# A change to a kernel

A Trainium2 kernel in raw Bass. Each change is traced through the code before it is run; then its result is given, and at the end why.

## The inputs

From the reference program:

~~~python
D_MODEL = 1024
BATCH = 1
SEQ = 256
DEPTH = 2
GRID_W = 64
CTX_LEN = 256
A_HEAD_DIM = 64
A_HEADS = D_MODEL // (2 * A_HEAD_DIM)
A_KV_HEADS = A_HEADS // 4
WINDOW = 128
A_BLOCK = WINDOW
ROPE_BASE = 10000.0
ROPE_AXIS = A_HEAD_DIM // 2
B_DV = 64
B_DK = B_DV // 2
B_HEADS = D_MODEL // (4 * B_DV)
GLA_RANK = 16
GLA_TAU = 16.0
GLA_CHUNK = 16
C_DH = 64
C_HEADS = D_MODEL // (4 * C_DH)
MLSTM_CHUNK = 64
MLSTM_CONV = 3
A_OUT = A_HEADS * A_HEAD_DIM
A_KV = A_KV_HEADS * A_HEAD_DIM
B_KW = B_HEADS * B_DK
B_VW = B_HEADS * B_DV
C_W = C_HEADS * C_DH
MIX_WIDTH = A_OUT + B_VW + C_W
IN_SPLITS = (A_OUT, A_KV, A_KV, B_KW, B_KW, B_VW, B_VW, GLA_RANK, GLA_RANK, C_W, C_W, C_W, 4 * C_HEADS, C_W)
IN_WIDTH = A_OUT + 2 * A_KV + 2 * B_KW + 2 * B_VW + 2 * GLA_RANK + 4 * C_W + 4 * C_HEADS
D_FF = 2816
FFN_RES = 0.5
N_MOD = 9
EPS = 1e-6
kernel_name = 'hybrid_headgroup_diffusion_block'
_drawn_inputs = setup_inputs
def setup_inputs(seed: int = 0) -> dict:
    key = jax.random.key(seed)
    ks = jax.random.split(key, 24)
    def nrm(k, shape, s):
        return jax.random.normal(k, shape, jnp.float32) * s
    n_l = DEPTH
    return {
        'x': nrm(ks[0], (BATCH, SEQ, D_MODEL), 1.0),
        'c': nrm(ks[1], (BATCH, D_MODEL), 1.0),
        'ctx': nrm(ks[2], (BATCH, CTX_LEN, D_MODEL), 1.0),
        'c_ctx': nrm(ks[3], (D_MODEL,), 1.0),
        'ada_w': nrm(ks[4], (n_l, D_MODEL, N_MOD * D_MODEL), D_MODEL ** -0.5),
        'ada_b': nrm(ks[5], (n_l, N_MOD * D_MODEL), 0.02),
        'norm_g': 1.0 + nrm(ks[6], (n_l, 6, D_MODEL), 0.02),
        'ffn1_wg': nrm(ks[7], (n_l, D_MODEL, D_FF), D_MODEL ** -0.5),
        'ffn1_wu': nrm(ks[8], (n_l, D_MODEL, D_FF), D_MODEL ** -0.5),
        'ffn1_wd': nrm(ks[9], (n_l, D_FF, D_MODEL), D_FF ** -0.5),
        'ffn2_wg': nrm(ks[10], (n_l, D_MODEL, D_FF), D_MODEL ** -0.5),
        'ffn2_wu': nrm(ks[11], (n_l, D_MODEL, D_FF), D_MODEL ** -0.5),
        'ffn2_wd': nrm(ks[12], (n_l, D_FF, D_MODEL), D_FF ** -0.5),
        'w_in': nrm(ks[13], (n_l, D_MODEL, IN_WIDTH), D_MODEL ** -0.5),
        'b_in': nrm(ks[14], (n_l, IN_WIDTH), 0.02),
        'w_out': nrm(ks[15], (n_l, MIX_WIDTH, D_MODEL), MIX_WIDTH ** -0.5),
        'attn_sink': nrm(ks[16], (n_l, A_HEADS), 0.5),
        'gla_w_alpha': nrm(ks[17], (n_l, 2, GLA_RANK, B_KW), GLA_RANK ** -0.5),
        'gla_b_alpha': nrm(ks[18], (n_l, 2, B_KW), 0.1),
        'gla_norm': 1.0 + nrm(ks[19], (n_l, B_VW), 0.02),
        'mlstm_conv': nrm(ks[20], (n_l, MLSTM_CONV, 2 * C_W), MLSTM_CONV ** -0.5),
        'mlstm_f_bias': jnp.linspace(3.0, 6.0, C_HEADS, dtype=jnp.float32) + nrm(ks[21], (n_l, 2, C_HEADS), 0.1),
        'mlstm_norm': 1.0 + nrm(ks[22], (n_l, C_W), 0.02),
    }
def setup_inputs(seed=0):
    import zlib
    import numpy as np
    out = dict(_drawn_inputs(seed))
    spreads = {}
    factors = {}
    for name, (base, spread) in spreads.items():
        noise = np.random.default_rng([zlib.crc32(name.encode()), seed]).standard_normal(out[name].shape)
        drawn = base * np.exp(spread * noise) if base else spread * noise
        out[name] = jnp.asarray(drawn.astype(out[name].dtype))
    for name, factor in factors.items():
        out[name] = (out[name] * factor).astype(out[name].dtype)
    return out
~~~

## The kernel

This version passes the check below. Parts that the changes do not touch are left out, as marked.

~~~python
import math
from contextlib import ExitStack
import concourse.bass as bass
from concourse import mybir
ALU = mybir.AluOpType
ACT = mybir.ActivationFunctionType
F32 = mybir.dt.float32
F32R = mybir.dt.float32r
U32 = mybir.dt.uint32
AX_X = mybir.AxisListType.X
P = 128
DM = 1024
KT = DM // P
# ... lines 14 to 36 left out
A_HEADS, A_DIM, A_GROUPS = 8, 64, 2
B_HEADS, B_DK, B_DV = 4, 32, 64
C_HEADS, C_DIM = 4, 64
RANK, TAU = 16, 16.0
FFN_RES = 0.5
# ... lines 42 to 49 left out
T_SMALL, T_GK, T_GQ, T_GV, T_K, T_V, T_Q, T_MQ, T_MK, T_GG, T_OG, T_MV = 0, 1, 2, 3, 5, 6, 7, 11, 13, 15, 17, 19
# ... lines 51 to 57 left out
GATE_ROW = 32
# ... lines 59 to 90 left out
def hybrid_block_kernel(nc, x, c, ctx_in, c_ctx, ada_w, ada_b, norm_g, ffn1_wg, ffn1_wu, ffn1_wd, ffn2_wg, ffn2_wu,
# ... lines 92 to 94 left out
    with ExitStack() as stack:
# ... lines 96 to 112 left out
        H = own("H", [P, KT, TOK])
# ... lines 114 to 125 left out
        tmp_a = [own(f"tmp_a{i}", [P, TOK]) for i in range(2)]
        tmp_b = [own(f"tmp_b{i}", [P, TOK]) for i in range(2)]
        sq_sum = tmp_b[0]
        RSTD_AT = cursor[0]
        rstd = own("rstd", [P, TOK])
        ident = own("ident", [P, P])
        ones = own("ones", [P, 1])
# ... lines 133 to 137 left out
        eps_col = own("eps_col", [P, 1])
# ... lines 139 to 146 left out
        (rows_x, rows_c, *rest) = overlay(HT_AT, HT_SIZE, [
            ("rows_x", [P, TT, DM], F32), ("rows_c", [2 * KT, P], F32),
# ... lines 149 to 151 left out
        (proj, v_tok, vm_tok, y_tok, y_att, rot, cos, sin, band, level_mask, w_alpha, sink, gate_sel, f_bias,
         att_mask, gla_cum, a_col, em_col, row_max, neg_max, row_sum, sink_exp, neg_sink, c_den, ml_s) = overlay(HT_AT, HT_SIZE, [
             ("proj", [P, N_PROJ, TOK], F32), ("v_tok", [P, TT, 3 * P], F32),
             ("vm_tok", [P, TT, C_HEADS, C_DIM + 1], F32), ("y_tok", [P, TT, DM // 2], F32),
# ... lines 156 to 162 left out
        CUM_AT = HT_AT + N_PROJ * sized([P, TOK], F32) + sum(sized(t, F32) for t in (
            [P, TT, 3 * P], [P, TT, C_HEADS, C_DIM + 1], [P, TT, DM // 2], [P, Q_TILES, TOK], [P, P], [P, LAT], [P, LAT], [P, 2, P],
# ... lines 165 to 190 left out
        bank = [stack.enter_context(nc.psum_tensor(f"bank{i}", [P, 512], F32)) for i in range(8)]
# ... lines 192 to 204 left out
        ada_summed, ada_rows, ada_turned, mod_part, mod_done, pick_ready, tables = (
            sem(n) for n in ("ada_summed", "ada_rows", "ada_turned", "mod_part", "mod_done", "pick_ready", "tables"))
        (c_loaded, x_loaded, ones_ready, eps_ready, rows_cleared, rows_loaded, c_silu, c_turned, c_ready, x_turned, x_copied,
         rows_turned, vec_ready, out_turned, out_stored, mix_cleared, mix_loaded) = (
            sem(n) for n in ("c_loaded", "x_loaded", "ones_ready", "eps_ready", "rows_cleared", "rows_loaded", "c_silu",
# ... lines 210 to 218 stand in the diff
               "gla_xk", "gla_xq", "gla_ex", "gla_k", "gla_qs", "gla_mm", "gla_put_act", "gla_put", "gla_cx",
               "gla_cqk", "gla_cmm", "gla_cput", "gla_o", "gla_ln", "gla_sqrt", "conv", "conv_part", "conv_k", "qk_ready", "gate_mm",
               "gate_row", "gate_act", "gate_turned", "gate_col", "kq_done", "xg_ready", "w_ready",
               "p_ready", "num_done", "hid_step", "ml_ln", "ml_sqrt", "y_tok_ready", "yt_turned", "yt_full", "yt_hi", "yt_ready")
        norm = {n: sem(n) for n in NORM}
        gated = {n: sem(n) for n in GATED}
        post = {n: sem(n) for n in POST}
# ... lines 226 to 255 left out
        def products(acc, wh, wl, xh, xl, first, last):
            nc.tensor.matmul(acc, wh, xh, start=first, stop=False)
# ... lines 258 to 277 left out
            return n % 2, n // 2
        ffn_w = {0: (ffn1_wg, ffn1_wu, ffn1_wd), 1: (ffn2_wg, ffn2_wu, ffn2_wd)}
        first_unit = {}
        for n, (kind, layer, _, _) in enumerate(units):
            first_unit.setdefault((kind, layer), n)
        def second_unit(layer, q):
# ... lines 284 to 289 stand in the diff
        OUT_ORDER = (4, 5, 0, 1, 2, 3, 6, 7)
        def groups(T):
            return [(0, 0), (1, 2)] + ([(2, 2)] if T == TOK else [])
        def pair_done(T, h, grp, d):
            if T == TOK:
                return 6 * h + 2 * grp + d + 1
# ... lines 296 to 298 left out
        def _(sp):
            sp.dma_start(rows_c[0:KT, :], c.rearrange("a (k p) -> (a k) p", p=P)).then_inc(c_loaded, 16)
            sp.dma_start(rows_c[KT:2 * KT, :], c_ctx.rearrange("(k p) -> k p", p=P)).then_inc(c_loaded, 16)
            sp.dma_start(ident[:], k_ident).then_inc(c_loaded, 16)
# ... lines 303 to 308 left out
            def gate_up(layer, q):
                n0 = first_unit[f"gu{q}", layer]
                src = [w[layer].rearrange("(k p) f -> p k f", p=P) for w in ffn_w[q][0:2]]
                def body(i):
                    for j in range(2):
                        s, k = (n0 + j) % 2, (n0 + j) // 2 + i
                        wait(sp, lo_ready[s], k)
                        for w in range(2):
                            sp.dma_start(raw[s][:, w * DM:(w + 1) * DM].rearrange("p (k c) -> p k c", k=KT),
# ... lines 318 to 332 left out
            for layer in range(DEPTH):
# ... lines 334 to 337 left out
                for t in range(N_PROJ):
# ... lines 339 to 342 left out
                    half = raw[s][:, t % 2 * DM:(t % 2 + 1) * DM]
# ... lines 344 to 357 left out
                def spread(x):
# ... lines 359 to 361 left out
                    sp.dma_start(g_all[d][:, 0:T], g_rows[row:row + 1, 0:T].to_broadcast([P, T])).then_inc(g_loaded[d], 16)
                att_rows = w_out[layer][0:A_HEADS * A_DIM].rearrange("(g j d) f -> g d j f", g=A_GROUPS, j=Q_TILES)
                other_rows = w_out[layer][A_HEADS * A_DIM:DM].rearrange("(k p) f -> p k f", p=P)
# ... lines 365 to 388 left out
        def _(pool):
# ... lines 390 to 422 left out
            def mixer_constants(layer):
                pool.wait_ge(post["ss_done"], 3 * layer + 1)
# ... lines 425 to 429 left out
                for dst, src in ((rot[:], k_rot), (att_mask[:, 0, P:2 * P], k_band[0]), (att_mask[:, 1, 0:P], k_band[1]), (cos[:], k_cos), (sin[:], k_sin),
# ... lines 431 to 435 left out
                                 (sink[:], attn_sink[layer:layer + 1, :].to_broadcast([P, A_HEADS])),
# ... lines 437 to 439 left out
            def gla(layer):
                m, T = mixer, width(layer, 1)
                cum_f, cum_b = gla_cum[:, 0, 0:T], gla_cum[:, 1, 0:T]
                def exponents(lev):
# ... lines 444 to 449 left out
                    nc.gpsimd.tensor_tensor(xk[:, :, 0, :], f[:, :, 0, half - 1:half].to_broadcast(shape), f[:, :, 0, :],
                                            ALU.subtract).then_inc(m["gla_xk"], 1)
                    nc.gpsimd.tensor_tensor(xk[:, :, 1, :], b[:, :, 1, 0:1].to_broadcast(shape), b[:, :, 1, :],
                                            ALU.subtract).then_inc(m["gla_xk"], 1)
                    wait(pool, m["gla_qs"], lev - 1)
                    nc.gpsimd.tensor_tensor(xq[:, :, 1, :], f[:, :, 1, :], f[:, :, 0, half - 1:half].to_broadcast(shape),
                                            ALU.subtract).then_inc(m["gla_xq"], 1)
                    nc.gpsimd.tensor_tensor(xq[:, :, 0, :], b[:, :, 0, :], b[:, :, 1, 0:1].to_broadcast(shape),
# ... lines 458 to 460 left out
                for lev in range(len(LEVELS)):
# ... lines 462 to 465 left out
                    nc.gpsimd.tensor_tensor(gla_kq[lev % 2][:, 0, 0:T], proj[:, T_GK, 0:T], gla_x[lev % 2][:, 0, 0:T],
                                            ALU.mult).then_inc(m["gla_k"], 1)
            def convolution(layer, T):
# ... lines 469 to 474 left out
                for tap in (1, 0, 2):
                    for j in range(2):
                        w = vec2[layer][:, V_CONV + 4 * tap + j:V_CONV + 4 * tap + j + 1]
                        dst, src = view(qk_conv[:, j, 0:T], T), view(proj[:, T_MQ + j, 0:T], T)
                        if tap == 1:
                            nc.gpsimd.tensor_scalar(dst, src, w, None, ALU.mult).then_inc(m["conv"], 1)
# ... lines 481 to 484 left out
                        nc.gpsimd.tensor_scalar(part, src, w, None, ALU.mult).then_inc(m["conv_part"], 1)
# ... lines 486 to 488 left out
            def shifts(layer, T):
                m, NQ = mixer, T // P
                for x in range(2 * C_HEADS):
# ... lines 492 to 494 left out
                    nc.gpsimd.tensor_tensor(xg[d][:, 0:NQ, :], band[:, 1 - d, :].unsqueeze(1).to_broadcast([P, NQ, P]),
                                            g_all[d][:, 0:T].rearrange("p (a b) -> p a b", b=P), ALU.subtract).then_inc(m["xg_ready"], 1)
            nc.gpsimd.memset(ones[:], 1.0).then_inc(ones_ready, 1)
            nc.gpsimd.memset(silu_c[:], 0.0).then_inc(eps_ready, 1)
            nc.gpsimd.memset(eps_col[:], EPS).then_inc(eps_ready, 1)
# ... lines 500 to 508 left out
            pool.wait_ge(post["ss_done"], 2)
# ... lines 510 to 512 left out
            ada_run(BESIDE[1, 0])
            mixer_constants(1)
            gla(1)
            convolution(1, LAT)
            shifts(1, LAT)
        @block.scalar
# ... lines 519 to 525 stand in the diff
                    act.wait_ge(ada_summed, SET_OF[o] + 1)
                elif summed(o):
                    act.wait_ge(ada_added, pairs_before(o + 1))
                else:
                    slot, n = quarter(o, QUARTERS - 1)
                    act.wait_ge(ada_used[slot], n + 1)
                wait(act, ada_turned, SET_OF[o])
                nc.scalar.activation(ada_row[:], (sum_acc if summed(o) else ada_acc)[:], ACT.Copy).then_inc(ada_rows, 1)
            def norm_in(layer, q, z, T):
                for k in range(KT):
                    if z == 0:
                        act.wait_ge(x_copied, k + 1)
                    else:
                        act.wait_ge(post["h_added"], KT * (z - 1) + k + 1)
                    if k == KT // 2 and z > 0:
                        split_hi(act, second_unit(layer, q))
                    wait(act, norm["sq_used"], KT * z + k - 1)
                    nc.scalar.activation(tmp_a[k % 2][:, 0:T], H[:, k, 0:T], ACT.Square).then_inc(norm["sq_ready"], 1)
                mean_root(T, norm["sq_used"], norm["rms_ready"], KT * z + KT)
# ... lines 545 to 548 left out
                for k in range(KT):
                    act.wait_ge(norm["scaled"], KT * z + k + 1)
                    for st in range(T // LAT):
                        part = tmp_b[k % 2][:, st * LAT:(st + 1) * LAT]
                        ins = nc.scalar.activation(part, part, ACT.Identity, bias=mod[layer][:, 3 * q, k, st:st + 1],
                                                   scale=mod[layer][:, 3 * q + 1, k, st:st + 1])
                    ins.then_inc(norm["moded"], 1)
                    act.wait_ge(norm["moded"], KT * z + k + 1)
                    nc.scalar.activation(u_hi[:, k, 0:T], tmp_b[k % 2][:, 0:T], ACT.Copy).then_inc(norm["uhi_ready"], 1)
            def gate_up(layer, q, g, T):
                n0 = first_unit[f"gu{q}", layer]
                def body(i):
                    if (layer, q) in BESIDE and i >= 2 and i - 2 < SUMMED and last_of_set(BESIDE[layer, q][0] + i - 2):
                        ada_row_out(BESIDE[layer, q][0] + i - 2)
                    for j in range(2):
# ... lines 564 to 568 left out
                        nc.scalar.activation(tmp_a[j][:, 0:T], bank[2 * j][:, 0:T], ACT.Silu).then_inc(gated["silu_ready"], 1)
                        act.wait_ge(gated["prod_ready"], FT * g + f + 1)
                        nc.scalar.activation(ht_hi[:, f, 0:T], tmp_b[j][:, 0:T], ACT.Copy).then_inc(gated["hthi_ready"], 1)
                steps(act, FT // 2, body)
            def post_tile(dst, z, t, b, T):
                if t >= 2:
                    act.wait_ge(post["ysq_added"], (KT - 1) * z + t - 1)
                nc.scalar.activation(tmp_a[b][:, 0:T], bank[4 + b][:, 0:T], ACT.Square).then_inc(post["ysq_ready"], 1)
                nc.scalar.activation(dst[:, t, 0:T], bank[4 + b][:, 0:T], ACT.Copy).then_inc(post["y_ready"], 1)
            def down(layer, q, z, T):
# ... lines 579 to 589 left out
                mean_root(T, post["ss_done"], post["ss_rms"], z + 1)
            def project(layer, m, T):
                n0 = first_unit["in", layer]
                for t in range(N_PROJ):
# ... lines 594 to 597 left out
                    rows = P if t != T_SMALL else GATE_ROW + 4 * C_HEADS
# ... lines 599 to 604 left out
                    nc.scalar.activation(proj[0:rows, t, 0:Tt], bank[t % 2][0:rows, 0:Tt], ACT.Identity,
                                         bias=vec2[layer][0:rows, t:t + 1]).then_inc(m["proj_ready"], 1)
                    gla_after(t, layer, m, T)
            def gla_after(t, layer, m, T):
                lev = t + 1 - FIRST_LEVEL
                if t == 2:
# ... lines 611 to 616 left out
                    nc.scalar.activation(z, z, ACT.Exp, scale=-1.0).then_inc(m["gla_act"], 1)
                    act.wait_ge(m["gate_act"], 1)
                    nc.scalar.activation(g_b[:], g_b[:], ACT.Exp, scale=-1.0).then_inc(m["gate_act"], 1)
                    act.wait_ge(m["gla_act"], 2)
                    nc.scalar.activation(z, z, ACT.Ln, bias=1.0).then_inc(m["gla_act"], 1)
                    act.wait_ge(m["gate_act"], 2)
                    nc.scalar.activation(g_b[:], g_b[:], ACT.Ln, bias=1.0).then_inc(m["gate_act"], 1)
                elif 0 <= lev < len(LEVELS):
                    act.wait_ge(m["gla_xk"], 2 * lev + 2)
                    act.wait_ge(m["gla_xq"], 2 * lev + 2)
                    nc.scalar.activation(gla_x[lev % 2][:, :, 0:T], gla_x[lev % 2][:, :, 0:T], ACT.Exp,
                                         scale=1.0 / TAU).then_inc(m["gla_ex"], 1)
# ... lines 629 to 639 left out
                elif lev == len(LEVELS):
# ... lines 641 to 643 left out
                    for d in range(2):
                        nc.scalar.activation(gla_x[0][:, d, 0:LAT], gla_cum[:, d, 0:LAT], ACT.Exp, scale=1.0 / TAU)\
                            .then_inc(m["gla_cx"], 1)
                        nc.scalar.activation(gla_x[0][:, d, LAT:TOK], gla_cum[:, d, LAT:TOK], ACT.Exp, scale=-1.0 / TAU,
                                             bias=bt_col[:, d:d + 1]).then_inc(m["gla_cx"], 1)
# ... lines 649 to 665 left out
                elif t == ROPE_AT + 2:
# ... lines 667 to 669 left out
                    nc.scalar.activation(em_col[:].rearrange("p a b -> p (a b)"), bank[GATE_BANK][:, TT * 64:2 * TT * 64], ACT.Exp,
                                         scale=-1.0).then_inc(m["gate_col"], 1)
            def mixing(layer, m, T):
# ... lines 673 to 689 left out
                def decays(x):
# ... lines 691 to 697 left out
                    for grp in range(T // LAT):
                        at = 2 * grp
                        for si in range(2):
                            nc.scalar.activation(W[at][:, si, si * P:(si + 1) * P], xg[d][:, 2 * grp + si, :], ACT.Exp,
                                                 bias=a_col[:, 2 * grp + si, r:r + 1])
                        ti = 1 - d
                        nc.scalar.activation(W[at][:, d, ti * P:(ti + 1) * P],
                                             G[:, grp * LAT + ti * P:grp * LAT + (ti + 1) * P], ACT.Exp,
                                             bias=a_col[:, 2 * grp + d, r:r + 1], scale=-1.0)
                    for j in range(2):
                        last = nc.scalar.activation(W[1][:, j, :], G[:, 0:LAT], ACT.Exp,
                                                    bias=a_col[:, 2 + j, r:r + 1], scale=-1.0)
# ... lines 710 to 712 left out
                for i in range(N):
# ... lines 714 to 719 left out
                    for g in range(A_GROUPS):
# ... lines 721 to 723 left out
                        nc.scalar.activation(probs[i % 2][:, g, 0:W], scores, ACT.Exp, bias=neg_max[:, e:e + 1],
                                             scale=A_DIM ** -0.5, accum_out=row_sum[:, e:e + 1]).then_inc(m["exp_done"], 1)
# ... lines 726 to 737 left out
                nc.scalar.activation(ml_s[:, 2, :, 0:NQ], ml_s[:, 1, :, 0:NQ], ACT.Sqrt, bias=eps_col[:], scale=1.0 / 64)\
                    .then_inc(m["ml_sqrt"], 1)
                for f in OUT_ORDER:
# ... lines 741 to 743 left out
                    else:
                        act.wait_ge(m["yt_full"], f - 3)
                        src = tmp_b[f % 2][:, 0:T]
                    nc.scalar.activation(u_hi[:, f, 0:T], src, ACT.Copy).then_inc(m["yt_hi"], 1)
            def head_norm(m, buffers, ln, root, streams):
                ln_s = buffers[2]
                for g in range(streams):
                    act.wait_ge(m[ln], 6 * g + 5)
                    nc.scalar.activation(ln_s[:, 2, 8 * g:8 * g + 8], ln_s[:, 1, 8 * g:8 * g + 8], ACT.Sqrt,
                                         bias=eps_col[:], scale=1.0 / 64).then_inc(m[root], 1)
            def project_out(layer, z, T):
# ... lines 755 to 760 left out
                mean_root(T, post["ss_done"], post["ss_rms"], z + 1)
# ... lines 762 to 767 left out
            for k in range(KT):
                act.wait_ge(x_turned, k + 1)
                nc.scalar.activation(H[:, k, :], bank[k % 4][:], ACT.Copy).then_inc(x_copied, 1)
            def vectors():
                act.wait_ge(rows_turned, 2 * DEPTH)
                for la in range(DEPTH):
                    nc.scalar.activation(vec1[la][:, 0, :], bank[4][:, la * P:la * P + MOD_TILES], ACT.Copy).then_inc(vec_ready, 1)
                    for q in range(3):
                        for kind in (1, 2):
                            at = (3 * q + kind) * KT
                            row = la * P + MOD_TILES + (2 * q + kind - 1) * KT
                            nc.scalar.activation(vec1[la][:, 1, at:at + KT], bank[4][:, row:row + KT], ACT.Copy,
                                                 scale=FFN_RES if kind == 2 and q != 1 else 1.0).then_inc(vec_ready, 1)
# ... lines 781 to 791 left out
                project_out(layer, z + 1, T)
                norm_in(layer, 2, z + 2, T)
                gate_up(layer, 1, 2 * layer + 1, T)
                down(layer, 1, z + 2, T)
            for n, (g, t) in enumerate(((0, 0), (0, 1), (1, 0))):
                act.wait_ge(out_turned, n + 1)
# ... lines 798 to 824 stand in the diff
                low(KT - 1)
            def ada_sums(o, r):
                slot, n = quarter(o, r)
                pair = pairs_before(o)
                at = ADA_SETS[SET_OF[o]].index(o)
# ... lines 830 to 833 left out
                for kk in range(2):
                    for e in range(2):
                        col = SILU_AT + SILU_STEP * (2 * r + kk) + e
                        acc, c_k = ada_sum[4 * (pair % 2) + 2 * (at % 2) + e], silu_c[:, col:col + 1]
                        if r + kk == 0:
                            ins = nc.vector.tensor_scalar(acc[:], ada_slot[slot][:, kk, :], c_k, None, ALU.mult)
                        else:
# ... lines 841 to 847 left out
                            ins = nc.vector.scalar_tensor_tensor(acc[:], ada_slot[slot][:, kk, :], c_k, acc[:], ALU.mult, ALU.add)
                        if kk + e < 2:
                            ins.then_inc(ada_part, 1)
                        else:
                            ins.then_inc(ada_used[slot], 1)
            def gate_up(layer, q, g, T):
                n0 = first_unit[f"gu{q}", layer]
                def body(i):
                    for j in range(2):
# ... lines 857 to 863 left out
                        nc.vector.tensor_tensor(tmp_b[j][:, 0:T], bank[2 * j + 1][:, 0:T], tmp_a[j][:, 0:T],
                                                ALU.mult).then_inc(gated["prod_ready"], 1)
                        dve.wait_ge(gated["hthi_ready"], FT * g + f + 1)
                        nc.vector.tensor_tensor(ht_lo[:, f, 0:T], tmp_b[j][:, 0:T], ht_hi[:, f, 0:T].bitcast(F32),
# ... lines 868 to 875 left out
            def add_squares(z, t, b, T, first):
                if t == KT - 1:
                    return
                dve.wait_ge(post["ysq_ready"], KT * z + t + 1)
                if first:
                    ins = nc.vector.tensor_copy(sq_sum[:, 0:T], tmp_a[b][:, 0:T])
                else:
                    dve.wait_ge(post["ysq_added"], (KT - 1) * z + t)
# ... lines 884 to 894 stand in the diff
                    if k + 1 < KT:
                        scale(k + 1)
                    dve.wait_ge(post["y_scaled"], KT * z + k + 1)
                    for st in range(T // LAT):
                        cols = slice(st * LAT, (st + 1) * LAT)
                        ins = nc.vector.scalar_tensor_tensor(H[:, k, cols], tmp_b[k % 2][:, cols],
                                                             mod[layer][:, 3 * q + 2, k, st:st + 1], H[:, k, cols],
                                                             ALU.mult, ALU.add)
                    ins.then_inc(post["h_added"], 1)
# ... lines 904 to 914 left out
            def mod_tables():
                dve.wait_ge(vec_ready, 8 * DEPTH)
                for la in range(DEPTH):
                    for mm in (1, 4, 7):
                        bias = vec1[la][:, 0, mm * KT:(mm + 1) * KT]
                        nc.vector.tensor_scalar(bias, bias, 1.0, None, ALU.add).then_inc(tables, 1)
# ... lines 921 to 923 left out
            def modulation(o):
                dve.wait_ge(ada_turned, SET_OF[o] + 1)
                for e, other in enumerate(ADA_SETS[SET_OF[o]]):
                    layer, b = ADA_ORDER[other]
                    at = b // 2 * KT + b % 2 * 4
                    bias, gain = (vec1[layer][:, w, at:at + 4].unsqueeze(2).to_broadcast([P, 4, 2]) for w in range(2))
                    this = mod[layer][:, b // 2, b % 2 * 4:b % 2 * 4 + 4, :]
                    new = columns(o)[:, 0:32].rearrange("p (k e) -> p k e", e=8)[:, :, 2 * e:2 * e + 2]
                    nc.vector.tensor_tensor(this, new, bias, ALU.add).then_inc(mod_part, 1)
                    dve.wait_ge(mod_part, other + 1)
                    nc.vector.tensor_tensor(this, this, gain, ALU.mult).then_inc(mod_done, 1)
            def mixing(layer, m, T):
# ... lines 936 to 940 left out
                nc.vector.tensor_scalar(neg_sink[:], sink[:], -1.0, None, ALU.mult).then_inc(m["sink_step"], 1)
# ... lines 942 to 952 left out
                def inverses(qb):
# ... lines 954 to 957 left out
                    nc.vector.reciprocal(row_sum[:, at], row_sum[:, at]).then_inc(m["den_step"], 1)
                def outputs(qb):
                    dve.wait_ge(m["den_ready"], qb + 1)
                    dve.wait_ge(m["pv_done"], Q_TILES * (qb + 1))
                    nc.vector.tensor_tensor(y_att[:, :, qb * P:(qb + 1) * P], bank[PV_BANK][:].rearrange("p (j q) -> p j q", q=P),
                                            den_inv[:].rearrange("p (j q) -> p j q", q=P), ALU.mult).then_inc(m["att_ready"], 1)
                def centred(h):
# ... lines 965 to 967 left out
                    nc.vector.tensor_scalar(ml_s[:, 3, h, 0:NQ], ml_s[:, 0, h, 0:NQ], -1.0 / 64, None, ALU.mult).then_inc(m["ml_ln"], 1)
                    dve.wait_ge(m["ml_ln"], n + 2)
                    nc.vector.tensor_tensor(y, y, ml_s[:, 3, h, 0:NQ].unsqueeze(2).to_broadcast([P, NQ, C_DIM]), ALU.add).then_inc(m["ml_ln"], 1)
                    dve.wait_ge(m["ml_ln"], n + 3)
                    nc.vector.tensor_tensor(ml_sq[:, 0:NQ, :], y, y, ALU.mult).then_inc(m["ml_ln"], 1)
# ... lines 973 to 975 left out
                def heads_done(x):
# ... lines 977 to 981 left out
                    def step(ins):
                        nonlocal n
                        n += 1
                        ins.then_inc(m["hid_step"], 1)
                        dve.wait_ge(m["hid_step"], n)
                    step(nc.vector.scalar_tensor_tensor(c_den[:, 0:NQ], den, -1.0, em_col[:, 0:NQ, 32 * d + h],
                                                        ALU.mult, ALU.max))
# ... lines 989 to 1079 left out
                def gated_out(f):
# ... lines 1081 to 1083 left out
                    nc.vector.scalar_tensor_tensor(tmp_b[f % 2][:, 0:T], bank[TURN_BANKS[f]][:, 0:T], vec2[layer][:, V_GLAN + f - 4:V_GLAN + f - 3],
                                                   proj[:, T_GG + f - 4, 0:T], ALU.mult, ALU.mult).then_inc(m["yt_full"], 1)
# ... lines 1086 to 1095 left out
                nc.vector.reciprocal(ml_s[:, 0, :, 0:NQ], ml_s[:, 2, :, 0:NQ]).then_inc(m["ml_ln"], 1)
                dve.wait_ge(m["ml_ln"], 5 * C_HEADS + 1)
                for tt in range(NQ):
                    ins = nc.vector.tensor_tensor(y_tok[:, tt, 256:512].rearrange("p (h d) -> p h d", d=C_DIM), hid[:, tt, :, :],
                                                  ml_s[:, 0, :, tt].unsqueeze(2).to_broadcast([P, C_HEADS, C_DIM]), ALU.mult)
                    if tt % 2 == 1:
                        ins.then_inc(m["y_tok_ready"], 1)
# ... lines 1103 to 1109 left out
            def rope(layer, m):
# ... lines 1111 to 1113 left out
                for b, t, n in pieces:
                    dve.wait_ge(m["rot_done"], b + 1)
                    shape = [P, n, LAT]
                    nc.vector.tensor_tensor(rope_tmp[:, 2 * b:2 * b + n, :], bank[2 + b][:, 0:n * LAT].rearrange("p (a t) -> p a t", a=n),
                                            sin[:].unsqueeze(1).to_broadcast(shape), ALU.mult).then_inc(m["rope_step"], 1)
                    nc.vector.tensor_tensor(proj[:, t:t + n, 0:LAT], proj[:, t:t + n, 0:LAT],
                                            cos[:].unsqueeze(1).to_broadcast(shape), ALU.mult).then_inc(m["rope_step"], 1)
# ... lines 1121 to 1131 left out
            def gla_after(t, layer, m, T):
                lev = t + 1 - FIRST_LEVEL
                if t == 2:
# ... lines 1135 to 1147 left out
                    for st in range(2):
# ... lines 1149 to 1151 left out
                        nc.vector.tensor_tensor_scan(gla_cum[:, 1, cols][:, ::-1], one, gla_z[:, 1, cols][:, ::-1], 0.0,
                                                     ALU.mult, ALU.add).then_inc(m["gla_cum_ready"], 1)
                    dve.wait_ge(m["gla_cum_ready"], 4)
                    nc.vector.tensor_scalar(bt_col[:, 0:1], gla_cum[:, 0, TOK - 1:TOK], 1.0 / TAU, None, ALU.mult).then_inc(m["gla_bt"], 1)
                    nc.vector.tensor_scalar(bt_col[:, 1:2], gla_cum[:, 1, LAT:LAT + 1], 1.0 / TAU, None, ALU.mult).then_inc(m["gla_bt"], 1)
                elif t == 3:
                    dve.wait_ge(m["proj_ready"], T_GQ + 1)
                    nc.vector.tensor_scalar(proj[:, T_GQ, 0:T], proj[:, T_GQ, 0:T], B_DK ** -0.5, None, ALU.mult).then_inc(m["gla_q"], 1)
                    dve.wait_ge(m["gla_q"], 1)
                elif 0 <= lev < len(LEVELS):
                    dve.wait_ge(m["gla_ex"], lev + 1)
                    wait(dve, m["gla_mm"], B_HEADS * (lev - 1))
                    nc.vector.tensor_tensor(gla_kq[lev % 2][:, 1, 0:T], proj[:, T_GQ, 0:T], gla_x[lev % 2][:, 1, 0:T],
                                            ALU.mult).then_inc(m["gla_qs"], 1)
# ... lines 1166 to 1169 left out
                elif lev == len(LEVELS):
                    dve.wait_ge(m["gla_mm"], B_HEADS * (lev - 1))
                    nc.vector.tensor_scalar(gla_kq[lev % 2][:, 1, 0:T], proj[:, T_GQ, 0:T], 2.0, None, ALU.mult).then_inc(m["gla_qs"], 1)
# ... lines 1173 to 1188 left out
            def keys_convolution(layer, m):
                dve.wait_ge(m["proj_ready"], T_MK + 2)
                dve.wait_ge(m["v_turned"], 2)
                for n, tap in enumerate((1, 0, 2)):
                    wait(dve, m["conv_k"], 2 * n)
                    for j in range(2, 4):
                        w = vec2[layer][:, V_CONV + 4 * tap + j:V_CONV + 4 * tap + j + 1]
                        dst, src = (t.rearrange("p (s t) -> p s t", t=LAT) for t in (qk_conv[:, j, :], proj[:, T_MQ + j, :]))
                        if tap == 1:
                            nc.vector.tensor_scalar(dst, src, w, None, ALU.mult).then_inc(m["conv_k"], 1)
                            continue
                        d, p = (dst[:, :, 1:LAT], src[:, :, 0:LAT - 1]) if tap == 0 else (dst[:, :, 0:LAT - 1], src[:, :, 1:LAT])
                        nc.vector.scalar_tensor_tensor(d, p, w, d, ALU.mult, ALU.add).then_inc(m["conv_k"], 1)
            def gate_rows(m, part_no):
                def scans(out_t, in_t, op0, base):
                    for part in range(2):
                        for d in range(2):
# ... lines 1206 to 1209 left out
                            first = 0.0 if part == 0 else out_t[r, end:end + 1]
# ... lines 1211 to 1213 left out
                            if op0 == ALU.mult:
                                ins = nc.vector.tensor_tensor_scan(o, one, x, first, ALU.mult, ALU.add)
                            else:
                                ins = nc.vector.tensor_tensor_scan(o, x, x, first, ALU.max, ALU.max)
                            ins.then_inc(m["gate_row"], 1)
# ... lines 1219 to 1245 left out
            def head_norm(m, buffers, ln, root, sources, ready, at):
                n = 0
                ln_c, ln_sq, ln_s = buffers
                for g, src in enumerate(sources):
                    if ready is not None:
                        dve.wait_ge(ready, g + 1)
# ... lines 1252 to 1258 left out
                    nc.vector.tensor_scalar(ln_s[:, 3, G], ln_s[:, 0, G], -1.0 / 64, None, ALU.mult).then_inc(m[ln], 1)
# ... lines 1260 to 1262 left out
                    nc.vector.tensor_tensor(ln_sq[:, G, :], ln_c[:, G, :], ln_c[:, G, :], ALU.mult).then_inc(m[ln], 1)
# ... lines 1264 to 1266 left out
                    nc.vector.reciprocal(ln_s[:, 0, G], ln_s[:, 2, G]).then_inc(m[ln], 1)
                    n += 6
                    dve.wait_ge(m[ln], n)
                    for t in range(2):
                        four = slice(8 * g + 4 * t, 8 * g + 4 * t + 4)
                        ins = nc.vector.tensor_tensor(y[:, t], ln_c[:, four, :],
                                                ln_s[:, 0, four].unsqueeze(2).to_broadcast([P, 4, 64]), ALU.mult)
                    ins.then_inc(m["y_tok_ready"], 1)
# ... lines 1275 to 1281 left out
            nc.vector.tensor_reduce(pick[:], ident[:].rearrange("p (j r) -> p r j", j=4)[:, 0:8, :], AX_X, ALU.add).then_inc(pick_ready, 1)
# ... lines 1283 to 1301 left out
        def _(pe):
# ... lines 1303 to 1306 left out
            def ada_quarter(o, r):
# ... lines 1308 to 1310 left out
                rows = 32 if len(members) == 1 else 8
# ... lines 1312 to 1314 left out
                for kk in range(2):
                    k = 2 * r + kk
                    lane, c0 = 32 * (k % 4), SILU_AT + SILU_STEP * k - 2 * at
                    last = nc.tensor.matmul(ada_acc[lane:lane + rows, :], silu_c[:, c0:c0 + rows], ada_slot[slot][:, kk, :],
# ... lines 1319 to 1344 left out
            def turn_block(o):
                members = ADA_SETS[SET_OF[o]]
                n = 2 * len(members)
                pe.wait_ge(ada_rows, SET_OF[o] + 1)
                wait(pe, mod_part, members[0])
                for t in range(4):
# ... lines 1351 to 1361 stand in the diff
                    ada_quarters(half[0], (2 * half[1], 2 * half[1] + 1))
            def gate_up(layer, q, g, z, T):
                n0 = first_unit[f"gu{q}", layer]
                def body(i):
                    for j in range(2):
# ... lines 1367 to 1371 left out
                        first = isinstance(i, int) and i + j == 0
                        turns = [(w, k) for k in range(KT) for w in range(2)] if first else \
                            [(w, k) for w in range(2) for k in range(KT)]
                        for w, k in turns:
                            if first and w == 0:
                                pe.wait_ge(norm["u_ready"], KT * z + k + 1)
                            last = products(bank[2 * j + w][:, 0:T], tile_of(w_hi[s], w * DM, k), tile_of(w_lo[s], w * DM, k),
# ... lines 1379 to 1382 left out
                            if j == 0 and i >= 2 and i - 2 < SUMMED and last_of_set(o - 2):
                                turn_block(o - 2)
                            if j == 1 and i >= 2 and i % 2 == 0 and i <= SUMMED:
                                add_partitions(o - 1)
                        late(layer, q, 2 * i + j)
# ... lines 1388 to 1397 stand in the diff
                def body(i):
                    for t in range(2):
                        wait(pe, post["y_ready"], KT * z + 2 * i + t - 1)
                        for j in range(2):
                            s = begin(n0 + 2 * t + j, i, 2)
# ... lines 1403 to 1414 left out
            def project(layer, m, z, T):
                n0 = first_unit["in", layer]
                def tile(t, k):
                    s = (n0 + t // 2) % 2
                    Tt = T if t in LAT_ONLY else TOK
                    rows = P if t != T_SMALL else GATE_ROW + 4 * C_HEADS
                    at = t % 2 * DM
                    return products(bank[t % 2][0:rows, 0:Tt], tile_of(w_hi[s], at, k)[:, 0:rows],
                                    tile_of(w_lo[s], at, k)[:, 0:rows], u_hi[:, k, 0:Tt], u_lo[:, k, 0:Tt], k == 0, k == KT - 1)
                s = begin(n0)
                for k in range(KT):
                    pe.wait_ge(norm["u_ready"], KT * z + k + 1)
                    first = tile(0, k)
                    last = tile(1, k)
                    if k == KT - 1:
                        first.then_inc(m["tile_done"], 1)
# ... lines 1431 to 1439 left out
            def gla_after(t, layer, m, z, T):
# ... lines 1441 to 1450 left out
                elif t == 5:
                    pe.wait_ge(m["proj_ready"], T_GV + 2)
                    pe.wait_ge(m["gla_z_ready"], 2)
                    for b in range(2):
                        for tt in range(2 * b, 2 * b + 2):
                            for v in range(2):
                                at = (tt % 2 * 2 + v) * P
                                last = nc.tensor.transpose(bank[6 + b][:, at:at + P], proj[:, T_GV + v, tt * P:(tt + 1) * P], ident[:])
# ... lines 1459 to 1523 left out
            def project_out(layer, m, z, T):
                n0 = first_unit["out", layer]
                pe.wait_ge(m["att_ready"], T // P)
                for u in range(KT // 2):
                    s = begin(n0 + u)
                    for t in range(2 * u, 2 * u + 2):
                        wait(pe, post["y_ready"], KT * z + t - 1)
# ... lines 1531 to 1670 left out
            nc.tensor.transpose(bank[0][:, 0:2 * KT], rows_c[:], ident[0:2 * KT, 0:2 * KT]).then_inc(c_turned, 1)
# ... lines 1672 to 1681 left out
            for la in range(DEPTH):
                for v in range(2):
                    at = (2 * v + la) * P
                    nc.tensor.transpose(bank[4][:, at:at + P], rows_v[2 * la + v][:], ident[:]).then_inc(rows_turned, 1)
# ... lines 1686 to 1705 left out
            for g in range(2):
                for cc in range(4):
                    pe.wait_ge(post["h_added"], KT * (3 * DEPTH - 1) + 4 * g + cc + 1)
                    for t in range(LAT // P):
                        ins = nc.tensor.transpose(bank[2 * t + g][:, cc * P:(cc + 1) * P], H[:, 4 * g + cc, t * P:(t + 1) * P], ident[:])
# ... lines 1711 to 1716 left out
def _constants():
    import numpy as np
    ident = np.eye(P, dtype=np.float32)
# ... lines 1720 to 1730 left out
    rows, cols = (tok // 64).astype(np.float32), (tok % 64).astype(np.float32)
# ... lines 1732 to 1764 left out
~~~

## The check

Each version is built for the chip and then run in the instruction-level simulator with its race detector on. The run must end, and the outputs must be finite and agree with the reference within bounds. A version can fail by a data race, a semaphore race, a deadlock, NaN or inf, wrong values, a read of memory that it has not written, or a refusal by the build. The simulator fills memory that was never written with NaN and refuses most reads of bytes that still belong to an earlier tile.

## Change 1, to the kernel above

~~~diff
--- before.py
+++ after.py
@@ -210,9 +210,9 @@
                              "c_turned", "c_ready", "x_turned", "x_copied", "rows_turned", "vec_ready",
                              "out_turned", "out_stored", "mix_cleared", "mix_loaded"))
         out_copied = [sem(f"out_copied{t}") for t in range(2 * LAT // P)]
-        NORM = ("sq_ready", "sq_used", "rms_ready", "rstd_ready", "scaled", "moded", "uhi_ready", "u_ready")
+        NORM = ("sq_ready", "sq_used", "rms_ready", "rstd_ready", "rstd_spread", "scaled", "moded", "uhi_ready", "u_ready")
         GATED = ("silu_ready", "prod_ready", "hthi_ready", "ht_ready")
-        POST = ("y_ready", "ysq_ready", "ysq_added", "ss_done", "ss_rms", "ss_rstd", "y_scaled", "h_added")
+        POST = ("y_ready", "ysq_ready", "ysq_added", "ss_done", "ss_rms", "ss_rstd", "ss_spread", "y_scaled", "h_added")
         MIX = ("proj_ready", "tile_done", "v_turned", "v_ready", "vm_ready", "rot_done", "rope_step", "score", "max_step",
                "exp_done", "turned", "pt_act", "pt_dve", "pv_done", "sink_step", "sink_sum", "sink_done", "den_step",
                "den_turned", "den_ready", "att_ready", "gla_z_mm", "gla_z_ready", "gla_act", "gla_la", "gla_cum_ready", "gla_bt", "gla_q",
@@ -284,6 +284,7 @@
             return first_unit["in" if q == 1 else f"gu{q // 2}", layer] + 1
         def width(layer, part):
             return LAT if layer == DEPTH - 1 and part > 0 else TOK
+        SPREAD_BANK = 5
         S_BANK, T_BANK, PV_BANK, KQ_BANK, NUM_BANK = 0, 2, 4, 5, 7
         GATE_BANK, MV_BANKS = 5, (7, 4)
         TURN_BANKS = {4: 5, 5: 6, 6: 7, 7: 5}
@@ -519,7 +520,8 @@
         def _(act):
             def mean_root(T, need, ready, need_count):
                 act.wait_ge(need, need_count)
-                nc.scalar.activation(rstd[:, 0:T], bank[7][:, 0:T], ACT.Sqrt, bias=eps_col[:], scale=1.0 / DM)\
+                rows = 32 * T // P
+                nc.scalar.activation(rstd[0:rows, 0:P], bank[7][0:rows, 0:P], ACT.Sqrt, bias=eps_col[0:rows], scale=1.0 / DM)\
                     .then_inc(ready, 1)
             def ada_row_out(o):
                 if o < FIRST_BLOCKS:
@@ -798,27 +800,28 @@
                 nc.scalar.activation(Y_ffn[:, 2 * t + g, :], bank[2 * t + g][:], ACT.Copy).then_inc(out_copied[2 * t + g], 1)
         @block.vector
         def _(dve):
-            def invert(need, need_count, ready, ready_count, T):
+            def invert(need, need_count, ready, T):
                 dve.wait_ge(need, need_count)
-                nc.vector.reciprocal(rstd[:, 0:T], rstd[:, 0:T]).then_inc(ready, 1)
-                dve.wait_ge(ready, ready_count)
+                rows = 32 * T // P
+                nc.vector.reciprocal(rstd[0:rows, 0:P], rstd[0:rows, 0:P]).then_inc(ready, 1)
             def norm_in(layer, q, z, T):
                 if z > 0:
                     split_lo(dve, second_unit(layer, q))
-                invert(norm["rms_ready"], z + 1, norm["rstd_ready"], z + 1, T)
+                invert(norm["rms_ready"], z + 1, norm["rstd_ready"], T)
                 if z == 0:
                     mod_tables()
                     split_lo(dve, 0)
                     for o in range(FIRST_BLOCKS):
                         modulation(o)
                 dve.wait_ge(mod_done, MODS_BEFORE[z])
+                dve.wait_ge(norm["rstd_spread"], z + 1)
                 def low(k):
                     dve.wait_ge(norm["uhi_ready"], KT * z + k + 1)
                     nc.vector.tensor_tensor(u_lo[:, k, 0:T], tmp_b[k % 2][:, 0:T], u_hi[:, k, 0:T].bitcast(F32),
                                             ALU.subtract).then_inc(norm["u_ready"], 1)
                 for k in range(KT):
                     wait(dve, norm["u_ready"], KT * z + k - 1)
-                    nc.vector.tensor_tensor(tmp_b[k % 2][:, 0:T], H[:, k, 0:T], rstd[:, 0:T], ALU.mult)\
+                    nc.vector.tensor_tensor(tmp_b[k % 2][:, 0:T], H[:, k, 0:T], bank[SPREAD_BANK][:, 0:T], ALU.mult)\
                         .then_inc(norm["scaled"], 1)
                     if k >= 1:
                         low(k - 1)
@@ -884,11 +887,12 @@
                     ins = nc.vector.tensor_tensor(sq_sum[:, 0:T], sq_sum[:, 0:T], tmp_a[b][:, 0:T], ALU.add)
                 ins.then_inc(post["ysq_added"], 1)
             def post_norm(layer, q, z, T, Y):
-                invert(post["ss_rms"], z + 1, post["ss_rstd"], z + 1, T)
+                invert(post["ss_rms"], z + 1, post["ss_rstd"], T)
                 dve.wait_ge(mod_done, MODS_BEFORE_POST[z])
+                dve.wait_ge(post["ss_spread"], z + 1)
                 def scale(k):
                     wait(dve, post["h_added"], KT * z + k - 1)
-                    nc.vector.tensor_tensor(tmp_b[k % 2][:, 0:T], Y[:, k, 0:T], rstd[:, 0:T], ALU.mult)\
+                    nc.vector.tensor_tensor(tmp_b[k % 2][:, 0:T], Y[:, k, 0:T], bank[SPREAD_BANK][:, 0:T], ALU.mult)\
                         .then_inc(post["y_scaled"], 1)
                 scale(0)
                 for k in range(KT):
@@ -1351,11 +1355,22 @@
                     last = nc.tensor.matmul(columns(o)[:, 8 * t:8 * t + n], ada_row[:, t * P:(t + 1) * P], pick[:, 0:n],
                                             start=True, stop=True)
                 last.then_inc(ada_turned, 1)
+            def token_sums(squares, T, first, last):
+                for g in range(T // P):
+                    ins = nc.tensor.matmul(bank[7][32 * g:32 * g + 32, 0:P], ones[:].to_broadcast([P, 32]), squares[:, g * P:(g + 1) * P],
+                                           start=first, stop=last)
+                return ins
+            def spread_rows(T):
+                for g in range(T // P):
+                    ins = nc.tensor.matmul(bank[SPREAD_BANK][:, g * P:(g + 1) * P], ones[32 * g:32 * g + 1].to_broadcast([1, P]),
+                                           rstd[32 * g:32 * g + 1, 0:P], start=True, stop=True)
+                return ins
             def norm_in(z, T):
                 for k in range(KT):
                     pe.wait_ge(norm["sq_ready"], KT * z + k + 1)
-                    nc.tensor.matmul(bank[7][:, 0:T], ones[:].to_broadcast([P, P]), tmp_a[k % 2][:, 0:T], start=(k == 0), stop=(k == KT - 1))\
-                        .then_inc(norm["sq_used"], 1)
+                    token_sums(tmp_a[k % 2], T, k == 0, k == KT - 1).then_inc(norm["sq_used"], 1)
+                pe.wait_ge(norm["rstd_ready"], z + 1)
+                spread_rows(T).then_inc(norm["rstd_spread"], 1)
             def late(layer, q, unit):
                 half = late_half(layer, q, unit)
                 if half is not None:
@@ -1388,10 +1403,11 @@
                 steps(pe, FT // 2, body)
             def sum_squares(z, T):
                 pe.wait_ge(post["ysq_added"], (KT - 1) * (z + 1))
-                nc.tensor.matmul(bank[7][:, 0:T], ones[:].to_broadcast([P, P]), sq_sum[:, 0:T], start=True, stop=False)
+                token_sums(sq_sum, T, True, False)
                 pe.wait_ge(post["ysq_ready"], KT * z + KT)
-                nc.tensor.matmul(bank[7][:, 0:T], ones[:].to_broadcast([P, P]), tmp_a[(KT - 1) % 2][:, 0:T], start=False, stop=True)\
-                    .then_inc(post["ss_done"], 1)
+                token_sums(tmp_a[(KT - 1) % 2], T, False, True).then_inc(post["ss_done"], 1)
+                pe.wait_ge(post["ss_rstd"], z + 1)
+                spread_rows(T).then_inc(post["ss_spread"], 1)
             def down(layer, q, g, z, T):
                 n0 = first_unit[f"dn{q}", layer]
                 half = FT // 2
~~~

### Trace

1. The diff, hunk by hunk.
 - Semaphore names: "rstd_spread" joins NORM and "ss_spread" joins POST.
 - `SPREAD_BANK = 5`.
 - `mean_root`: Sqrt covers rows `32 * T // P` and 128 columns of bank 7 and `rstd`, with `eps_col[0:rows]`.
 - `invert`: reciprocal on the same small block; the DVE self-wait and `ready_count` go.
 - `norm_in` (DVE): waits `rstd_spread`; the multiplier is now `bank[SPREAD_BANK][:, 0:T]`.
 - `post_norm`: the same, with `ss_spread`.
 - PE: new `token_sums` (bank 7) and `spread_rows` (bank 5); `norm_in` uses both and waits `rstd_ready`.
 - `sum_squares`: both again, and it waits `ss_rstd`.

2. Shapes. For T=512, g runs 0..3 and writes `bank[7][32 * g:32 * g + 32, 0:P]`: partitions 0-31, 32-63, 64-95, 96-127. The stationary operand is `ones[:].to_broadcast([P, 32])`, K=128, M=32; the moving operand is `squares[:, g * P:(g + 1) * P]`, N=128. Each of the 32 rows of block g holds the sum over 128 features for tokens 128g..128g+127. For T=256, g is 0..1 and rows 0-63 are written. `rows = 32 * T // P` gives 128 and 64, so Sqrt and reciprocal touch only written rows.

3. Accumulation bits. Does the start of block g=1 wipe the group open in block g=0? In `norm_in`, k=0 issues four matmuls with start, then k=1..7 accumulate. The Trainium skill's PSUM page says `first_mm` clears the 2 KiB bank only on the 32-partition quadrants written. Each block is exactly one quadrant, so all four groups stay open independently. `token_sums(sq_sum, T, True, False)` followed by `(…, False, True)` has the same shape. Columns 128-511 are neither written nor read by the norm. This closes.

4. Values of the spread. Matmul g uses `ones[32 * g:32 * g + 1].to_broadcast([1, P])` with K=1, M=128, and `rstd[32 * g:32 * g + 1, 0:P]` with K=1, N=128. The output is 128 partitions × columns 128g..128g+127, each column equal to 1.0 times the rstd of its token. Row 32g of `rstd` was produced from bank 7 row 32g, block g. The token mapping is right. Each start clears bits but not data, and each column range is one complete group, so an earlier range keeps its numbers. T=256 fills 0:256, exactly what DVE reads.

5. Operand legality. Start partitions 0/32/64/96 for both stationary and moving operands match the TensorE row positions; `ada_acc[lane:lane + rows, :]` with `lane = 32 * (k % 4)` already uses column positions up to 96. Operands are F32 on both sides. The DVE `tensor_tensor` has one SBUF input (H or Y) and one PSUM input, so the one-PSUM-input limit holds. ACT reads PSUM and writes SBUF at partition 0. `ones` is initialised by the GpSimd memset, and the old matmuls already read every partition of it.

6. Row tiles. The four spread matmuls sit at row positions 0, 32, 64, 96 and write one bank over all quadrants, with only queue order among them. The PSUM page warns that different row tiles writing one bank × quadrant at once collide. Could they overlap? Their inputs are ready together and no wait stands between them. On silicon this is a real exposure. Within the queue, matmuls start and complete in program order, and the byte ranges are disjoint columns, so no value is lost by ordering. Whether the check's detector counts two instructions of one engine as a bank conflict is not shown by the printed lines. The suspicion stays open as a risk.

7. The semaphore chain, norm_in at z. PE increments `sq_used` to 8z+8; ACT `mean_root` waits that, writes `rstd`, increments `rms_ready` to z+1; DVE `invert` waits z+1, writes `rstd` in place, increments `rstd_ready` to z+1; PE waits z+1, spreads, increments `rstd_spread` to z+1; DVE waits z+1. Each semaphore has one incrementing engine and one increment per z. The removed DVE wait guarded DVE's own reading of `rstd`; DVE no longer reads it, and PE now holds the wait. No race on `rstd`.

8. Deadlock at z=0. PE now blocks on `rstd_ready` inside `norm_in`. DVE runs `invert` first, before `mod_tables`, `split_lo(dve, 0)` and the modulations. `invert` needs only `rms_ready`, which needs only `sq_used`. So the PE block is released without modulation. The DVE wait on `rstd_spread` comes after modulation, and PE has already been freed by then. For z=1, DVE first does `split_lo(dve, second_unit(layer, q))`; ACT supplies `split_hi` at k=4, before `mean_root`, so it does not depend on the spread. No cycle is visible.

9. Deadlock after a post sum. PE waits `ss_rstd`; DVE `post_norm` opens with `invert`, which needs `ss_rms` from ACT, which needs `ss_done` from PE, incremented before PE blocks. `dve.wait_ge(mod_done, MODS_BEFORE_POST[z])` comes after the reciprocal. PE's next printed consumer, `norm_in`, needed `h_added` through ACT in any case. Closed on the printed lines.

10. Bank 5, earlier users. In `down`, `post_tile` reads `bank[4 + b]`, so b=1 uses bank 5; t=7 is Square then Copy on ACT. PE spreads only after `ss_rstd`, which follows ACT's Sqrt, queued behind that Copy on a strict FIFO whose instruction increments mark completion. FIFO issue alone is not completion, but `post_norm` already reads `Y[:, k, 0:T]`, written by those Copies, with no printed wait other than the `ss_rms` chain. The spread sits on the same chain.

11. Bank 5, later users. After `norm_in`, gate-up matmuls use banks 0-3, and for the first unit wait `u_ready` KT*z+k+1 up to 8z+8. `low(k)` for k=7 follows the scaling of k=7 through `scaled`, `moded`, `uhi_ready`. So every DVE read of bank 5 precedes the `down` write there. `project` likewise waits all eight `u_ready` before its first tiles finish, ahead of GATE_BANK and KQ_BANK uses. After `post_norm`, the next spread waits `rstd_ready`, issued by DVE past the last `h_added`. The definitions of `ada_acc` and `columns` are left out; `down` itself owns banks 4 and 5, and nothing printed places the ada work in bank 5.

12. Reuse of `rstd` and bank 7. The next Sqrt into `rstd` waits `sq_used` or `ss_done`, produced by PE matmuls behind the spread; matmuls complete in order, so the spread's reads are over. The next `token_sums` into bank 7 follows a PE wait that itself followed Sqrt. `RSTD_AT` marks an overlay whose users are left out, but the lifetime of `rstd` only shrinks, ending before `u_ready` or `h_added`.

13. `sq_used` is attached to the last of the four block matmuls; completion in order covers the other three, so ACT cannot overwrite `tmp_a[k % 2]` early. Two new semaphores are small growth.

14. Weighing. Arithmetic, written bits, chains and bank 5 lifetimes close. The riskiest new access is DVE's read of bank 5, closed by the waits on `rstd_spread` and `ss_spread` and by `u_ready` before the next bank 5 matmul. What remains is the row-tile exposure of step 6, possible rather than certain, and the hidden ada bank placement. The forecast is a pass.

Verdict before the run: it passes the check (chance of passing: 70 in 100).

### Result

The version failed with a data race.

~~~text
PsumBankConflict: PSUM bank conflict (core 0): PE WRITE(bank5) and the earlier PE WRITE(bank5) both use PSUM bank 5, partitions 0-31, and nothing orders them: the earlier instruction is PE instruction #66 and engine PE is only synchronized with PE instructions through #65. PSUM collision: two Tensor Engine matmuls from different row tiles (stationary operands at SBUF partitions 0 and 32, tiling mode 32x128) write the same PSUM bank quadrant (partitions 0-127 and 0-127) without ordering. The PE array runs different row tiles of one tiling mode concurrently; on trn2 this is NRT error 1004 (PSUM_COLLISION) at 4 or more fp32 columns per matmul and silently wrong sums at 1-2 columns.
Prior Instruction I-7355 :  PE Matmult wait:S[rstd_ready]>=1 out=[dt.float32@bank5_set:[[512, 128], [1, 128]]] in=[dt.float32@rstd_64_set:[[512, 1], [1, 128]], dt.float32@ones_66_set:[[1, 1], [0, 128]]] start_tensor_calc=True stop_tensor_calc=True tile_size=(32, 128) tile_position=(0, 0) 
Current Instruction I-7356 :  PE Matmult out=[dt.float32@bank5_set+128:[[512, 128], [1, 128]]] in=[dt.float32@rstd_64_set+16384:[[512, 1], [1, 128]], dt.float32@ones_66_set+32:[[1, 1], [0, 128]]] start_tensor_calc=True stop_tensor_calc=True tile_size=(32, 128) tile_position=(32, 0) 
~~~

## Trying a fix

Step 6 left this open: I-7355 and I-7356 are the g=0 and g=1 matmuls of `spread_rows`, at tile_position (0, 0) and (32, 0), both writing bank5. One row position for every g is needed; column 32g of `ident` selects row 32g without extra waits.

~~~diff
--- before.py
+++ after.py
@@ -1362,7 +1362,8 @@
                 return ins
             def spread_rows(T):
+                rows = 32 * T // P
                 for g in range(T // P):
-                    ins = nc.tensor.matmul(bank[SPREAD_BANK][:, g * P:(g + 1) * P], ones[32 * g:32 * g + 1].to_broadcast([1, P]),
-                                           rstd[32 * g:32 * g + 1, 0:P], start=True, stop=True)
+                    ins = nc.tensor.matmul(bank[SPREAD_BANK][:, g * P:(g + 1) * P], ident[0:rows, 32 * g:32 * g + 1].to_broadcast([rows, P]),
+                                           rstd[0:rows, 0:P], start=True, stop=True)
                 return ins
             def norm_in(z, T):
~~~

Every spread matmul of a call now starts at partition 0 with 128 or 64 rows, so queue order suffices. The identity column gives 1.0 times the wanted row plus zeros times other written, finite rows, and `ident` was already used by the opening transposes. No count or space changes. The remaining risk is a second fault hidden behind the first: ada work in bank 5, or an overlay at `RSTD_AT`, both in left-out lines. A pass is likely. Chance of passing: 82 in 100.

The patched version passed the check.

The run confirms that one row position clears the conflict and that no second fault shows in the check; the patched version was not run on a chip. The patch cures the fault: no wait is added, and the small Sqrt and reciprocal of the change stay. It gives up only the one-row contraction, now 128 or 64 rows. One row position was not strictly needed, as the try said: a semaphore wait between the spread matmuls would have ordered them too. The ada placement and the `RSTD_AT` overlay stay unread in left-out lines. `token_sums` needs no mending.

## Why change 1 failed

The deciding rule stands in the message and in the Trainium skill's PSUM page: two TensorE writes from different row tiles of one tiling mode into one bank × quadrant collide unless synchronised, and queue order does not suffice. Before the change, the norm's matmuls contracted over all 128 partitions of `ones` and the squares, so they shared one row tile, and bank 5 received no spread. A chip would be harmed by the failing version: the page measures the error at 4 or more columns per matmul, and here each has 128.

The trace in hindsight. Step 6 found the exact place and kept it open as a risk, but played it down: "Within the queue, matmuls start and complete in program order, and the byte ranges are disjoint columns, so no value is lost by ordering." Program order does not serialise row tiles of one tiling mode; the TensorE page gives about 4 ns between starts of packed tiles, and the PSUM page says collision goes by bank × quadrant, not by address. The step was right that no printed line tells whether the detector counts two instructions of one engine, but the PSUM page names this same-engine pair as a `PSUM_COLLISION`, which was reason enough to forecast a failure.

Step 14 then called the exposure "possible rather than certain", yet no wait stands inside the loop of `spread_rows`, so the pair is unordered in every run. It also named DVE's read of bank 5 the riskiest new access, when the access that failed is the writes of the spread matmuls to that bank. Step 5 is right that row starts 0/32/64/96 are legal, but a legal position says nothing of which row tiles may write one bank together. Step 3's separate quadrants in `token_sums` hold, and the patched version keeps them. Step 7's "one increment per z" does not fit `sq_used`, which rises by eight per z, as the step's own count has it; the fault does not turn on this.

To carry over. When a change issues matmuls whose small-K operands start at different 32-partition offsets, check whether their outputs share a PSUM bank quadrant; disjoint columns and the TensorE queue do not order different row tiles of one tiling mode.
